# A change to a kernel

A Trainium2 kernel in raw Bass. Each change is traced through the code before it is run; then its result is given, and at the end why.

## The inputs

From the reference program:

~~~python
D_MODEL = 1024
BATCH = 1
SEQ = 256
DEPTH = 1
HG_HEADS = 4
HG_KDIM = 128
HG_VDIM = 128
HG_WIDTH = HG_HEADS * HG_KDIM
CHUNK = 32
LRU_WIDTH = 512
LRU_BLOCKS = 8
LRU_BLOCK_DIM = LRU_WIDTH // LRU_BLOCKS
CONV_WIDTH = 4
LRU_C = 8.0
D_MIX = HG_WIDTH + LRU_WIDTH
D_IN = 4 * HG_WIDTH + 2 * LRU_WIDTH
D_FF = -(-8 * D_MODEL // (3 * 256)) * 256
EPS = 1e-6
D_MIX_2 = D_MODEL
HEAD_DIM = 64
RET_WIDTH = D_MIX_2 // 2
SB_WIDTH = D_MIX_2 - RET_WIDTH
N_RET_HEADS = RET_WIDTH // HEAD_DIM
N_SB_HEADS = SB_WIDTH // HEAD_DIM
RET_CHUNK = 128
SB_BLOCK = 128
ROPE_BASE = 10000.0
IN_COLS = 4 * RET_WIDTH + 3 * SB_WIDTH
N_KEYS = 128
N_EXPERTS = N_KEYS * N_KEYS
PEER_HEADS = 8
PEER_TOPK = 16
PEER_QDIM = 256
PEER_HALF = PEER_QDIM // 2
PEER_BLOCK = 128
_drawn_inputs = setup_inputs
def setup_inputs(seed=0):
    out = dict(first_inputs(seed))
    for name, value in second_inputs(seed + 1).items():
        if name != "x":
            out[name + "_2"] = value
    return out
def setup_inputs(seed=0):
    import zlib
    import numpy as np
    out = dict(_drawn_inputs(seed))
    spreads = {}
    factors = {'hg_norm_w': 3.828,
     'lru_ba': 38.463,
     'lru_bx': 24.39,
     'sb_q_gain_2': 2.954,
     'sb_k_gain_2': 2.955,
     'ffn_norm_w': 3.146}
    for name, (base, spread) in spreads.items():
        noise = np.random.default_rng([zlib.crc32(name.encode()), seed]).standard_normal(out[name].shape)
        drawn = base * np.exp(spread * noise) if base else spread * noise
        out[name] = __import__('jax').numpy.asarray(drawn.astype(out[name].dtype))
    for name, factor in factors.items():
        out[name] = (out[name] * factor).astype(out[name].dtype)
    return out
~~~

## The kernel

This version passes the check below. Parts that the changes do not touch are left out, as marked.

~~~python
import math
from contextlib import ExitStack
import numpy as np
import concourse.bass as bass
from concourse import mybir
ALU = mybir.AluOpType
ACT = mybir.ActivationFunctionType
F32 = mybir.dt.float32
F32R = mybir.dt.float32r
U32 = mybir.dt.uint32
I32 = mybir.dt.int32
AX_X = mybir.AxisListType.X
T = 256
D = 1024
KD = D // 128
# ... lines 16 to 75 left out
    def up(self, name):
        self.n += 1
        assert self.value.setdefault(name, self.n) == self.n, name
        return self.sem, 1
    def at(self, name):
        return self.sem, self.value.get(name, 1)
# ... lines 82 to 100 left out
def build(nc, xT, vecs, cst, decay, pos, w_in, w_out, w_gu, w_down, ada, w_in2, w_out2, w_q, w_iv, w_sv, w_rv, subk, lru_w,
          peer, out):
    ctx = ExitStack()
    with ctx:
# ... lines 105 to 114 left out
        arena = sb("arena", 14 * 1024)
# ... lines 116 to 123 left out
        xn = sb("xn", 2048)
# ... lines 125 to 129 left out
        rstd = sb("rstd", 512)
# ... lines 131 to 134 left out
        bcu = sb("bcu", 16, U32)
        abu = sb("abu", 32, U32)
        pb = [ctx.enter_context(nc.psum_tensor(f"pb{i}", [128, 512], F32)) for i in range(8)]
        def blk(i, n=1024):
            return arena[:, i * 1024:i * 1024 + n]
        def v3(ap, m):
            return ap.rearrange("p (n m) -> p n m", m=m)
# ... lines 142 to 152 left out
        xk = lambda k: one_(xn, k)
        hi_of = lambda k: one_(xhi, k)
        lo_of = lambda k: one_(xlo, k)
        ah_of = lambda j: one_(ahi, j % 4)
# ... lines 157 to 163 stand in the diff
        s_row = [sem(f"s_row{i}") for i in range(16)]
        HI, LOV, USED = (Steps(sem(n)) for n in ("s_hi_split", "s_rest_split", "s_unit_used"))
        XHI, XLO, GHI, GLO = (Steps(sem(n)) for n in ("s_x_hi", "s_x_rest", "s_glu_hi", "s_glu_rest"))
        PN, AN, VN = (Steps(sem(n)) for n in ("s_pe_norm", "s_act_norm", "s_dve_norm"))
# ... lines 168 to 173 left out
        PQ, AQ, VQ = (Steps(sem(n)) for n in ("s_pe_query", "s_act_query", "s_dve_query"))
        VT, VTI = Steps(sem("s_dve_topk")), Steps(sem("s_dve_ids"))
        AE = Steps(sem("s_act_gate"))
        VD, AD, PU = (Steps(sem(n)) for n in ("s_dve_dots", "s_act_weights", "s_pe_rows"))
        VO = Steps(sem("s_dve_out"))
        ALL = [HI, LOV, USED, XHI, XLO, GHI, GLO, PN, AN, VN, PH, AH, VH, PL, AL, VL, PG, AG, VG, PM, AM, VM, PS, AS, VS,
               PR, AR, VR, PQ, AQ, VQ, VT, VTI, AE, VD, AD, PU, VO]
        units, place, nth, before, last, groups = [], [], [], [], {}, []
        def unit(src, where=None):
# ... lines 183 to 228 left out
        at = len(units) + len(units) % 2
# ... lines 230 to 274 left out
        sub = [subk_sb[:, 0:1024], subk_sb[:, 1024:2048]]
        r1, r2 = one_(rstd, 0), one_(rstd, 1)
        rq2, rk2, sbq, sbk, rv, sv, rgs = (blk(i) for i in range(7))
        scR = [arena[:, 7 * 1024 + i * 384:7 * 1024 + (i + 1) * 384] for i in range(4)]
        w9 = 9 * 1024 - 512
        az, be, st = ([arena[:, w9 + (4 * a + i) * 384:w9 + (4 * a + i + 1) * 384] for i in range(4)] for a in range(3))
        raw, tmp, yr, ys = sq[:, 0:1024], sq[:, 1024:2048], xn[:, 0:1024], xn[:, 1024:2048]
        SC = [blk(0, 2048), blk(2, 2048)]
        h2t, x2t, g2b = [blk(4), blk(5)], sq[:, 0:1024], subk_sb[:, 0:1024]
        pk = arena[:, 8 * 1024:11 * 1024]
        dgr = [arena[:, 11 * 1024 + i * 128:11 * 1024 + (i + 1) * 128] for i in range(8)]
        gated_out = blk(2)
        xg = [arena[:, 2 * 1024 + 129 * k:2 * 1024 + 129 * (k + 1)] for k in range(KD)]
        rtok, ws = small[:, 0:1], small[:, 2:4]
        qry = [sq[:, 0:512], sq[:, 512:1024]]
        dg = sq[:, 1024:2048]
        f32c = lambda o, n: pk[:, o:o + n]
        tsv, tif, abf, iab = f32c(0, 32), f32c(32, 32), f32c(64, 32), f32c(96, 32)
        bsv, nb, ssum = f32c(128, 16), f32c(144, 1), f32c(145, 1)
        sc2 = f32c(160, 256)
        cand, cand2 = f32c(416, 256), f32c(672, 256)
        eq = f32c(928, 512)
        gts, aa, ae, ex = f32c(1440, 256), f32c(1696, 256), f32c(1952, 256), f32c(2208, 256)
# ... lines 298 to 308 stand in the diff
        def sq_slot(k):
            return 0 if k == 0 else 2 + (k - 1) % 6
        def diag(ap):
            return bass.AP(ap.tensor, ap.offset, [ap.ap[0], [256, 2], [1, 128]])
        where = {}
# ... lines 314 to 331 left out
        def pe(e):
            freed_at = {}
            turn, ring = [0], [[0, 1, 2, 3]]
            def bank(until, i=None):
                if i is None:
                    i = ring[0][turn[0] % len(ring[0])]
                    turn[0] += 1
                if freed_at.get(i) is not None:
                    st_, name = freed_at[i]
                    e.wait_ge(*st_.at(name))
                freed_at[i] = until
                return i
# ... lines 344 to 397 left out
            def sums(name, keep, until):
# ... lines 399 to 401 left out
                e.wait_ge(*VN.at((name, "part", 6)))
# ... lines 403 to 406 left out
            def plain_sums():
                b = where["x1"] = bank((AN, "x1ln"))
                e.wait_ge(*VN.at(("x1", "part", 2)))
                e.matmul(pb[b][:, 0:T], c_("ones"), x1s[:, 0:T], start=True, stop=True).then_inc(*PN.up("x1"))
            def residual(us8, name, steps_, between):
                bs = []
                def first(i):
# ... lines 414 to 493 left out
            for gi in range(2):
                for i in range(2):
# ... lines 496 to 503 left out
                    mm.then_inc(*PL.up("gates" if gi == 1 and i == 1 else ("gates", gi, i)))
# ... lines 505 to 703 left out
            for i in range(4):
                bank((VN, ("wo2", 2 * i + 1, 0)), outs[i])
# ... lines 706 to 708 left out
            for i in range(2):
                bank((AN, ("t1gate", 4 * i + 3)), 6 + i)
            def first_query(ks):
                for k in ks:
                    e.wait_ge(*VN.at(("n3", "xg", k)))
                    for j in range(2):
                        if k == 0:
                            e.wait_ge(*landed(U_wq[j]))
                        mm = e.matmul(pb[where["qry", 0, 0]][:, j * 129:(j + 1) * 129], slot(U_wq[j])[:, kc(k)], xg[k],
# ... lines 718 to 724 stand in the diff
            e.matmul(pb[b][:, 0:128], c_("ones"), sq[:, 0:128], start=True, stop=False)
            e.wait_ge(*AN.at(("n3", "sq", 7)))
            e.matmul(pb[b][:, 0:128], c_("ones"), one_(sq, sq_slot(7))[:, 0:128], start=False, stop=True).then_inc(*PN.up(("n3", 0)))
            first_query(range(4, 8))
            b = where["rtok"] = bank((AN, "rtok"))
            e.wait_ge(*AN.at(("n3", "rstd", 0)))
            e.matmul(pb[b][:, 0:1], rstd[:, 0:128], c_("ident")[:, 0:1], start=True, stop=True).then_inc(*PN.up("rtok"))
# ... lines 732 to 734 left out
            def query_tile(h, tile):
                b = where["qry", h, tile] = bank((AQ, ("qry", h, tile)))
                for k in range(KD):
                    e.wait_ge(*AN.at(("n3", "full", k, tile)))
                    for j in range(2):
                        u = U_wq[2 * h + j]
                        if k == 0 and tile == 0:
                            e.wait_ge(*landed(u))
                        mm = e.matmul(pb[b][:, j * 128:(j + 1) * 128], slot(u)[:, kc(k)], xk(k)[:, tile * 128:(tile + 1) * 128],
                                      start=k == 0 and j == 0, stop=k == KD - 1, skip_group_check=True)
                        if k == KD - 1 and tile == 1:
                            mm.then_inc(*USED.up(u))
                        elif k == KD - 1 and j == 1:
                            mm.then_inc(*PQ.up(("qry", h)))
            def query_half(h, j):
                if j == 0:
                    where["qry", h] = bank((AQ, ("qry", h)))
                u = U_wq[2 * h + j]
                e.wait_ge(*landed(u))
                for k in range(KD):
                    mm = e.matmul(one_(pb[where["qry", h]], j), slot(u)[:, kc(k)], xk(k), start=k == 0, stop=k == KD - 1)
# ... lines 756 to 765 stand in the diff
                        mm = e.matmul(pb[b][:, (2 * i + p) * 128:(2 * i + p + 1) * 128],
                                      qry[h % 2][:, p * T + tile * 128:p * T + tile * 128 + 128],
                                      sub[h // 4][:, c * 128:(c + 1) * 128], start=True, stop=True)
                mm.then_inc(*PQ.up(("SC",) + name))
            def turned(src, tile, name):
                for g in range(2):
                    b = bank((AQ, (name, g)))
# ... lines 773 to 775 left out
                    mm.then_inc(*PQ.up((name, g)))
            def gate_rows():
                for g in range(2):
                    b = bank((AQ, ("g2b", g)))
                    where["g2b", g] = b
                    for n in range(4):
                        k = 4 * g + n
                        e.wait_ge(*VQ.at(("dg", k)))
                        mm = e.matmul(pb[b][:, n * 128:(n + 1) * 128], c_("ones"), dg[:, k * 128:(k + 1) * 128], start=True, stop=True)
                    mm.then_inc(*PQ.up(("g2b", g)))
            def add_rows(i):
                for col in GR[i]:
                    tile = col // 128
                    o = rows_at[row_of[col][0]]
                    begin, end = col % 128 == 0, col % 128 == 127
                    if begin:
                        bank((VO, (tile, 0)), 4 + 2 * tile)
                        bank((VO, (tile, 1)), 5 + 2 * tile)
                    e.wait_ge(s_row[row_of[col][0]], row_of[col][1])
                    e.wait_ge(*AD.at(("dg", col)))
                    mm = e.matmul(pb[4 + 2 * tile][:, :], dgr[col % 8], o[:, 1024:1536], start=begin, stop=end)
                    if end:
# ... lines 798 to 804 stand in the diff
            turned(xk, 0, ("h2t", 0))
            for i in (2, 3):
                second_out(i, range(4, 8))
            for i in range(4):
                second_out(i, range(4))
            def second_sums():
                b = where["n3", 1] = bank((AN, ("n3", "ln", 1)))
                e.wait_ge(*AN.at(("n3", "squares")))
                for k in range(KD):
# ... lines 814 to 841 stand in the diff
            def split(new):
                for u in new:
                    if nsplit[u] >= WS:
# ... lines 845 to 850 left out
            def square(name, k):
                if k == 7:
                    e.wait_ge(*VN.at((name, "part", 1)))
# ... lines 854 to 859 left out
            def inv_root(name):
                e.wait_ge(*AN.at((name, "ln")))
                e.activation(one_(rstd, 0), one_(stdt, 0), ACT.Exp, scale=-0.5).then_inc(*AN.up((name, "rstd")))
            def x_hi(name, shift=None):
                for k in range(KD):
                    e.wait_ge(*VN.at((name, "xn", k)))
# ... lines 866 to 872 left out
            def residual(us8, name, between):
# ... lines 874 to 878 left out
                for i in range(4):
# ... lines 880 to 882 left out
                    for j in range(2):
                        e.wait_ge(*VN.at((name, 2 * i + j)))
# ... lines 885 to 944 left out
            for gi, (dst, bias) in enumerate(((ff, "ba"), (lf, "bx"))):
# ... lines 946 to 949 left out
                for i in range(2):
                    e.wait_ge(*PL.at("gates" if gi == 1 and i == 1 else ("gates", gi, i)))
# ... lines 952 to 987 left out
            def hg_norm():
                for hp in range(2):
# ... lines 990 to 994 left out
                    e.activation(half(rstd, 0), half(stdt, 0), ACT.Exp, scale=-0.5).then_inc(*AH.up(("hr", hp)))
# ... lines 996 to 1026 left out
            for i in range(4):
                for n in (2 * i, 2 * i + 1):
                    e.wait_ge(*VN.at(("dn", n)))
# ... lines 1030 to 1032 left out
            e.activation(r2, one_(stdt, 0), ACT.Exp, scale=-0.5).then_inc(*AN.up(("n2", "rstd")))
# ... lines 1034 to 1088 left out
            for i in range(2):
                e.dma_start(sub[i], subk[:, i * 1024:(i + 1) * 1024]).then_inc(s_sub, 16)
# ... lines 1091 to 1148 left out
            def n3_root(tile):
                cols = slice(tile * 128, (tile + 1) * 128)
                e.wait_ge(*PN.at(("n3", tile)))
                e.activation(stdt[:, cols], pb[where["n3", tile]][:, 0:128], ACT.Ln, scale=1.0 / D, bias=c_("eps")).then_inc(*AN.up(("n3", "ln", tile)))
                e.wait_ge(*AN.at(("n3", "ln", tile)))
                if tile == 0:
                    e.activation(rstd[:, 256:384], stdt[:, cols], ACT.Exp, scale=0.5).then_inc(*AN.up("std"))
                e.activation(rstd[:, cols], stdt[:, cols], ACT.Exp, scale=-0.5).then_inc(*AN.up(("n3", "rstd", tile)))
            for k in range(KD):
                if k == 7:
                    e.wait_ge(*VN.at(("n3", "part", 1)))
                e.wait_ge(*VN.at(("wo2", k, 0)))
                e.activation(one_(sq, sq_slot(k))[:, 0:128], hk(k)[:, 0:128], ACT.Square).then_inc(*AN.up(("n3", "sq", k)))
            n3_root(0)
            def shifted(tile):
                cols = slice(tile * 128, (tile + 1) * 128)
                for k in range(KD):
                    e.wait_ge(*VN.at(("n3", "xn", tile)))
                    e.activation(xk(k)[:, cols], xk(k)[:, cols], ACT.Identity, bias=mod[:, 24 + k:25 + k],
                                 scale=g2s[:, k:k + 1] if tile else 1.0).then_inc(*AN.up(("n3", "full", k, tile)))
# ... lines 1169 to 1172 left out
                                 scale=mod[:, 16 + n:17 + n]).then_inc(*AN.up(("t1gate", n)))
            def second_squares():
                e.wait_ge(*VN.at("t1"))
                e.activation(v3(sq[:, :], T)[:, :, 128:256], v3(hT[:, :], T)[:, :, 128:256], ACT.Square).then_inc(*AN.up(("n3", "squares")))
# ... lines 1177 to 1183 stand in the diff
                e.wait_ge(*USED.at(U_wq[2 * h + 1]))
                if h == 4:
                    e.wait_ge(*PQ.at(("SC", 2, 0)))
                    e.wait_ge(*PQ.at(("SC", 0, 1)))
                else:
                    e.wait_ge(*PQ.at({3: ("SC", 1, 1), 5: ("SC", 3), 6: ("SC", 2, 1), 7: ("SC", 5)}[h]))
                e.activation(qry[h % 2], pb[where["qry", h]][:, :], ACT.Copy).then_inc(*AQ.up(("qry", h)))
            def scores(h, tiles):
                name = (h,) if len(tiles) == 2 else (h, tiles[0])
                e.wait_ge(*PQ.at(("SC",) + name))
                for i, tile in enumerate(tiles):
                    a = e.activation(SC[tile][:, h * 256:(h + 1) * 256], pb[where[("SC",) + name]][:, i * 256:(i + 1) * 256], ACT.Copy)
                a.then_inc(*AQ.up(("SC",) + name))
            def turned(dst, name):
                for g in range(2):
                    e.wait_ge(*PQ.at((name, g)))
                    e.activation(dst[:, g * 512:(g + 1) * 512], pb[where[name, g]][:, :], ACT.Copy).then_inc(*AQ.up((name, g)))
            def choose(n):
                e.wait_ge(*VT.at((n, "nb")))
                if n == 0:
                    e.wait_ge(*AN.at("rtok"))
                e.activation(ex[:, n * 16:(n + 1) * 16], bsv, ACT.Exp, bias=nb, scale=1.0 if n else rtok,
                             accum_out=ssum).then_inc(*AE.up(n))
            def prepare(i):
                e.wait_ge(*VD.at(("dot", GR[i][-1])))
                cols = slice(GR[i].start, GR[i].stop)
                e.activation(ae[:, cols], aa[:, cols], ACT.Gelu).then_inc(*AD.up(("gelu", i)))
                e.wait_ge(*VD.at(("act", i)))
                for col in GR[i]:
                    if col >= 8:
                        e.wait_ge(*PU.at(("row", col - 8)))
                    e.activation(dgr[col % 8], c_("ident"), ACT.Copy, scale=ae[:, col:col + 1]).then_inc(*AD.up(("dg", col)))
            def finish(tile):
                for g in range(2):
                    gsl = slice(g * 512, (g + 1) * 512)
                    e.wait_ge(*VO.at((tile, "x", g)))
                    e.dma_start(out[tile * 128:(tile + 1) * 128, gsl], x2t[:, gsl]).then_inc(s_out, 16)
            shifted(0)
            e.wait_ge(*PN.at("rtok"))
            e.activation(rtok, pb[where["rtok"]][:, 0:1], ACT.Copy).then_inc(*AN.up("rtok"))
            query_tile(1, 0)
# ... lines 1225 to 1269 stand in the diff
                for u in new:
                    e.wait_ge(*HI.at(u))
                    e.tensor_tensor(lo_w(u), slot(u), hi_w(u).bitcast(F32), SUB).then_inc(*LOV.up(u))
# ... lines 1273 to 1275 left out
            def part(name, k):
# ... lines 1277 to 1279 left out
                if k > 1:
                    e.wait_ge(*VN.at((name, "part", k - 1)))
                a1, o = one_(sq, 0), one_(sq, sq_slot(k))
                e.tensor_tensor(a1, a1, o, ADD).then_inc(*VN.up((name, "part", k)))
            def normed(name, scale, rs, shift=None):
# ... lines 1285 to 1291 left out
                e.wait_ge(*AN.at((name, "rstd")))
                for k in range(KD):
                    e.scalar_tensor_tensor(out=xk(k), in0=hk(k), scalar=scale(k), in1=rs, op0=MUL, op1=MUL).then_inc(*VN.up((name, "xn", k)))
# ... lines 1295 to 1297 left out
            def residual(us8, name, between, gate=None):
# ... lines 1299 to 1304 left out
                for i in range(4):
# ... lines 1306 to 1309 left out
                    for j in range(2):
                        k = 2 * i + j
                        o = one_(pb[where[name, i]], j)
                        if gate is None:
                            e.tensor_tensor(hk(k), hk(k), o, ADD).then_inc(*VN.up((name, k)))
                        else:
                            e.scalar_tensor_tensor(out=hk(k), in0=o, scalar=gate(k), in1=hk(k), op0=MUL, op1=ADD).then_inc(*VN.up((name, k)))
# ... lines 1317 to 1393 left out
            e.tensor_tensor(v3(sf, CH), bl, v3(bb, CH), SUB).then_inc(*VH.up("d"))
# ... lines 1395 to 1412 left out
            for tile in range(2):
                e.wait_ge(*PH.at(("sc", tile)))
                e.copy_predicated(v3(half(scT, tile), 128), hgm, v3(pb[6 + tile][:, :], 128)).then_inc(*VH.up(("sc", tile)))
# ... lines 1416 to 1423 left out
                    e.tensor_copy(Sof(1), pb[b][:, :]).then_inc(*VH.up(("S", 1)))
# ... lines 1425 to 1518 left out
            def sums_of_32(half_):
                e.wait_ge(*VM.at(("turned", half_)))
                e.tensor_reduce(red[:, 96 * half_:96 * half_ + 96], v3(acct, 32), AX_X, ADD).then_inc(*VM.up(("red", half_)))
# ... lines 1522 to 1555 left out
            for i in range(4):
                e.wait_ge(*(PG.at(("dn", i)) if i < 3 else USED.at(U_dn[NF - 1])))
                for n_ in (2 * i, 2 * i + 1):
                    e.tensor_tensor(hk(n_), hk(n_), one_(pb[4 + i], n_ % 2), ADD).then_inc(*VN.up(("dn", n_)))
# ... lines 1560 to 1565 left out
            def scale_x1():
                e.wait_ge(*AN.at("r1"))
                for k in range(KD):
                    e.scalar_tensor_tensor(out=hk(k), in0=hk(k), scalar=vc("fin", k), in1=r1, op0=MUL, op1=MUL).then_inc(*VN.up(("x1", k)))
# ... lines 1570 to 1606 left out
            def rope_turn(name, dst, i):
                e.wait_ge(*AR.at((name, "raw", i)))
                e.tensor_tensor(v3(half(dst, i), T), v3(half(raw, i), T), cb, MUL).then_inc(*VR.up((name, "cos", i)))
                e.wait_ge(*VR.at((name, "cos", i)))
                e.wait_ge(*PR.at((name, "rot", i)))
                e.tensor_tensor(v3(half(raw, i), T), v3(pb[where[name, "rot", i]][:, :], T), sb_, MUL).then_inc(*VR.up((name, "sin", i)))
# ... lines 1613 to 1640 left out
            for i, n_ in enumerate((1024, 512, 256)):
                e.wait_ge(*(VN.at(("x1", "part", i - 1)) if i else AN.at(("x1", "sq", 1))))
                e.tensor_tensor(x1s[:, 0:n_], x1s[:, 0:n_], x1s[:, n_:2 * n_], ADD).then_inc(*VN.up(("x1", "part", i)))
# ... lines 1644 to 1694 left out
            for k in range(KD):
                e.wait_ge(*VN.at(("x1", k)))
            def n3_part(k):
                e.wait_ge(*AN.at(("n3", "sq", k)))
                if k:
                    if k > 1:
                        e.wait_ge(*VN.at(("n3", "part", k - 1)))
                    e.tensor_tensor(sq[:, 0:128], sq[:, 0:128], one_(sq, sq_slot(k))[:, 0:128], ADD).then_inc(*VN.up(("n3", "part", k)))
            e.tensor_copy(arena[:, 2 * 1024 + 128:2 * 1024 + 8 * 129:129], mod[:, 24:32]).then_inc(*VN.up(("n3", "shift")))
            for n in range(KD):
                e.wait_ge(*PR.at(("wo2", n // 2)))
                e.scalar_tensor_tensor(out=hk(n)[:, 0:128], in0=pb[where["wo2"][n // 2]][:, (n % 2) * 128:(n % 2 + 1) * 128],
                                       scalar=mod[:, 16 + n:17 + n], in1=hk(n)[:, 0:128], op0=MUL, op1=ADD).then_inc(*VN.up(("wo2", n, 0)))
                if n:
# ... lines 1709 to 1724 stand in the diff
                e.tensor_tensor(h1, h1, v3(gated_out, 128), ADD).then_inc(*VN.up("t1"))
            def second_norm():
                e.wait_ge(*AN.at(("n3", "rstd", 1)))
                e.tensor_tensor(v3(xn[:, :], T)[:, :, 128:256], v3(hT[:, :], T)[:, :, 128:256],
                                rstd[:, 128:256].unsqueeze(1).broadcast_to([128, 8, 128]), MUL).then_inc(*VN.up(("n3", "xn", 1)))
            def top16(src, tmp_, vals, idx, *name):
                e.max(vals[:, 0:8], src).then_inc(*VT.up((*name, "max")))
                e.wait_ge(*VT.at((*name, "max")))
                e.max_index(idx[:, 0:8], vals[:, 0:8], src).then_inc(*VT.up((*name, "index")))
                e.match_replace(tmp_, vals[:, 0:8], src, NEG).then_inc(*VT.up((*name, "rest")))
                e.wait_ge(*VT.at((*name, "rest")))
                e.max(vals[:, 8:16], tmp_).then_inc(*VT.up((*name, "max2")))
                e.wait_ge(*VT.at((*name, "max2")))
# ... lines 1738 to 1752 stand in the diff
            def pair_up(n):
                e.wait_ge(*VT.at((n, 1, "index2")))
# ... lines 1755 to 1805 stand in the diff
            def gates(n):
                e.wait_ge(*AE.at(n))
# ... lines 1808 to 1816 stand in the diff
                o = rows_at[s][:, 0:1024]
                e.wait_ge(s_row[s], v)
                if col % 128 == 0:
                    for g in range(2):
                        e.wait_ge(*AQ.at((("h2t", tile), g)))
                e.tensor_tensor_reduce(o, o, h2t[tile], 1.0, 0.0, MUL, ADD, aa[:, col:col + 1]).then_inc(*VD.up(("dot", col)))
            def weigh(i):
                cols = slice(GR[i].start, GR[i].stop)
                e.wait_ge(*AD.at(("gelu", i)))
                e.wait_ge(*VT.at((GR[i].start // 16, "gates")))
                e.tensor_tensor(ae[:, cols], ae[:, cols], gts[:, cols], MUL).then_inc(*VD.up(("act", i)))
# ... lines 1828 to 1836 stand in the diff
                    e.wait_ge(*(PU.at(("half", tile)) if g == 0 else PU.at(("row", 128 * tile + 127))))
                    e.wait_ge(*AQ.at(("g2b", g)))
                    if tile == 0 and g == 0:
                        e.wait_ge(*PQ.at(("g2b", 1)))
                    if tile:
                        e.wait_ge(*VO.at((0, "x", g)))
                    e.tensor_tensor(dg[:, gsl], pb[4 + 2 * tile + g][:, :], g2b[:, gsl], MUL).then_inc(*VO.up((tile, g)))
# ... lines 1844 to 1874 stand in the diff
            free += [(place[U_wo2[2 * i]] // 2, (USED.at(U_wo2[2 * i + 1]),)) for i in range(4)]
            after = {GR[i - 1][-1]: h for i, h in second_at.items()} | {GR[i - 1][-1]: h for i, (h, j) in query_at.items() if j}
            uses = [0] * len(rows_at)
            for col in range(256):
                s, until = free.pop(0)
                uses[s] += 1
                row_of[col] = (s, 16 * uses[s])
                if col == 0:
                    e.wait_ge(*VTI.at("half"))
                elif col == 8 or col % 16 == 0:
                    e.wait_ge(*VTI.at(col // 16))
                for step in until:
                    e.wait_ge(*step)
                e.indirect_dma_start(rows_at[s], None, peer,
                                     bass.IndirectOffsetOnAxis(ap=idsb[:, col:col + 1], axis=0)).then_inc(s_row[s], 16)
                free.append((s, (PU.at(("row", col)),)))
                if col in after:
                    h = after[col]
# ... lines 1893 to 1965 left out
~~~

## The check

Each version is built for the chip and then run in the instruction-level simulator with its race detector on. The run must end, and the outputs must be finite and agree with the reference within bounds. A version can fail by a data race, a semaphore race, a deadlock, NaN or inf, wrong values, a read of memory that it has not written, or a refusal by the build. The simulator fills memory that was never written with NaN and refuses most reads of bytes that still belong to an earlier tile.

## Change 1, to the kernel above

~~~diff
--- before.py
+++ after.py
@@ -157,7 +157,7 @@
         al_of = lambda j: one_(alo, j % 4)
         kc = lambda k: slice(k * 128, (k + 1) * 128)
         MUL, ADD, SUB, MAX, MIN = ALU.mult, ALU.add, ALU.subtract, ALU.max, ALU.min
-        LNEXP, SIGM = "natural_log_exp_and_others", "sigmoid_and_others"
+        LNEXP, SIGM, GELU = "natural_log_exp_and_others", "sigmoid_and_others", "gelu_and_others"
         s_x = [sem(f"s_x{i}") for i in range(4)]
         s_cst, s_cst2, s_vec, s_pos, s_sub, s_out = (sem(n) for n in ("s_cst", "s_cst2", "s_vec", "s_pos", "s_sub", "s_out"))
         s_slot = [sem(f"s_slot{i}") for i in range(SLOTS + 8)]
@@ -298,11 +298,13 @@
         rows_at = [ring_sb[:, p * 2048:(p + 1) * 2048] for p in range(SLOTS // 2)] + [blk(6, 2048), xn[:, :]]
         rows_at += [whi_rows[:, i * 1024:(i + 2) * 1024] for i in range(0, WS, 2)] + [x_rows[:, i * 2048:(i + 1) * 2048] for i in range(2)]
         rows_at += [blk(12, 2048)]
-        GR = [range(0, 2), range(2, 4)] + [range(i, i + 4) for i in range(4, 248, 4)] + [range(i, i + 1) for i in range(248, 256)]
+        GR = [range(i, i + 2) for i in range(0, 8, 2)] + [range(i, i + 4) for i in range(8, 240, 4)]
+        GR += [range(i, i + 2) for i in range(240, 244, 2)] + [range(i, i + 1) for i in range(244, 256)]
         NB = len(GR)
-        second_at = {3: 0, 4: 1, 9: 2}
-        query_at = {5: (3, 0), 6: (3, 1)} | {4 * h - 9 + j: (h, j) for h in range(4, 8) for j in range(2)}
-        choose_at = {4: 2, 9: 3} | {4 * n - 5: n for n in range(4, 16)}
+        second_at = {4: 0, 5: 1, 10: 2}
+        query_at = {6: (3, 0), 7: (3, 1)} | {4 * h - 8 + j: (h, j) for h in range(4, 8) for j in range(2)}
+        piece_at = {c + j: (n, j) for n, c in [(2, 16), (3, 28)] + [(n, 16 * n - 24) for n in range(4, 16)] for j in range(8)}
+        choose_at = {7: 2, 10: 3} | {4 * n - 3: n for n in range(4, 16)}
         NS = 4
         def Sof(c):
             return Sst[:, (c % NS) * 512:(c % NS + 1) * 512]
@@ -718,7 +720,7 @@
                                       start=k == 0 and j == 0, stop=k == KD - 1, skip_group_check=True)
                 if ks[-1] == KD - 1:
                     mm.then_inc(*PQ.up(("qry", 0)))
-            where["qry", 0, 0] = bank((VQ, ("qry", 0, 0)))
+            where["qry", 0, 0] = bank((VQ, ("qry", 0, 0, 1)))
             first_query(range(4))
             b = where["n3", 0] = bank((AN, ("n3", "ln", 0)))
             e.wait_ge(*VN.at(("n3", "part", 6)))
@@ -756,10 +758,8 @@
                 mm.then_inc(*USED.up(u))
             def scores(h, tiles):
                 name = (h,) if len(tiles) == 2 else (h, tiles[0])
-                b = where[("SC",) + name] = bank((VT, (h, 1, "max2")) if name == (0, 0) else (AQ, ("SC",) + name))
-                if h == 0 and tiles[0] == 0:
-                    e.wait_ge(s_sub, 32)
-                e.wait_ge(*(VQ if name == (0, 0) else AQ).at(("qry",) + name))
+                b = where[("SC",) + name] = bank((AQ, ("SC",) + name))
+                e.wait_ge(*AQ.at(("qry",) + name))
                 for i, tile in enumerate(tiles):
                     for p in range(2):
                         c = (2 * h + p) % 8
@@ -798,7 +798,13 @@
                         mm.then_inc(*PU.up(("half", tile)))
                     e.matmul(pb[5 + 2 * tile][:, :], dgr[col % 8], o[:, 1536:2048], start=begin,
                              stop=end).then_inc(*PU.up(("row", col)))
-            scores(0, (0,))
+            for p in range(2):
+                b = where["first", p] = bank((VT, (0, p, "max2")))
+                if p == 0:
+                    e.wait_ge(s_sub, 32)
+                e.wait_ge(*VQ.at(("qry", 0, 0, p)))
+                e.matmul(pb[b][:, 0:128], qry[0][:, p * T:p * T + 128], sub[0][:, p * 128:(p + 1) * 128], start=True,
+                         stop=True).then_inc(*PQ.up(("SC", 0, 0, p)))
             rest()
             query_tile(1, 0)
             scores(1, (0,))
@@ -814,28 +820,28 @@
                     mm = e.matmul(pb[b][:, 0:128], c_("ones"), one_(sq, k)[:, 128:256], start=k == 0, stop=k == KD - 1)
                 mm.then_inc(*PN.up(("n3", 1)))
             for i in range(NB + 1):
-                if i == 60:
+                if i == 61:
                     keep_clock(10)
                 if i:
                     add_rows(i - 1)
                 if i == 1:
                     query_tile(2, 0)
+                    second_sums()
                 if i == 2:
-                    second_sums()
                     scores(2, (0,))
-                if i - 2 in second_at:
-                    scores(second_at[i - 2], (1,))
-                if i - 2 in query_at and query_at[i - 2][1]:
-                    scores(query_at[i - 2][0], (0, 1))
+                if i - 1 in second_at:
+                    scores(second_at[i - 1], (1,))
+                if i - 1 in query_at and query_at[i - 1][1]:
+                    scores(query_at[i - 1][0], (0, 1))
                 if i in second_at:
                     query_tile(second_at[i], 1)
                 if i in query_at:
                     query_half(*query_at[i])
-                if i == 10:
+                if i == 11:
                     turned(xk, 1, ("h2t", 1))
-                if i == 13:
+                if i == 14:
                     gate_rows()
-                if i in (28, 60):
+                if i in (29, 61):
                     turned(hk, i // 32, ("x2t", i // 32))
         def act(e):
             la = Lookahead(groups)
@@ -1177,7 +1183,7 @@
             def query_tile(h, tile):
                 e.wait_ge(*(USED.at(U_wq[2 * h + 1]) if tile else PQ.at(("qry", h))))
                 if h == 2:
-                    e.wait_ge(*PQ.at(("SC", 4) if tile else ("SC", 0, 0)))
+                    e.wait_ge(*PQ.at(("SC", 4) if tile else ("SC", 0, 0, 1)))
                 e.activation(v3(qry[h % 2], T)[:, :, tile * 128:(tile + 1) * 128], v3(pb[where["qry", h, tile]][:, 0:256], 128),
                              ACT.Copy).then_inc(*AQ.up(("qry", h, tile)))
             def query(h):
@@ -1225,45 +1231,48 @@
             scores(1, (0,))
             turned(h2t[0], ("h2t", 0))
             choose(0)
+            e.preload_act_table_set(GELU)
             second_gate(range(4))
             for i in range(NB + 1):
-                if i == 2:
-                    n3_root(1)
+                if i in choose_at:
+                    choose(choose_at[i])
                 if i < NB:
                     prepare(i)
                 if i == 0:
                     second_gate(range(4, 8))
+                    second_squares()
                 if i == 1:
+                    query_tile(2, 0)
+                if i == 2:
+                    e.preload_act_table_set(LNEXP)
                     choose(1)
-                    query_tile(2, 0)
-                    second_squares()
-                if i == 2:
+                    n3_root(1)
+                    e.preload_act_table_set(GELU)
                     scores(2, (0,))
+                if i == 3:
                     shifted(1)
-                if i - 3 in second_at:
-                    scores(second_at[i - 3], (1,))
-                if i - 3 in query_at and query_at[i - 3][1]:
-                    scores(query_at[i - 3][0], (0, 1))
                 if i - 1 in second_at:
-                    query_tile(second_at[i - 1], 1)
+                    scores(second_at[i - 1], (1,))
                 if i - 1 in query_at and query_at[i - 1][1]:
-                    query(query_at[i - 1][0])
-                if i in choose_at:
-                    choose(choose_at[i])
-                if i == 10:
+                    scores(query_at[i - 1][0], (0, 1))
+                if i in second_at:
+                    query_tile(second_at[i], 1)
+                if i in query_at and query_at[i][1]:
+                    query(query_at[i][0])
+                if i == 11:
                     turned(h2t[1], ("h2t", 1))
-                if i == 13:
+                if i == 14:
                     for g in range(2):
                         e.wait_ge(*PQ.at(("g2b", g)))
                         e.activation(g2b[:, g * 512:(g + 1) * 512], pb[where["g2b", g]][:, :], ACT.Copy).then_inc(*AQ.up(("g2b", g)))
-                if i == 28:
+                if i == 29:
                     e.wait_ge(*PQ.at(("SC", 7)))
                     turned(x2t, ("x2t", 0))
-                if i == 60:
+                if i == 61:
                     e.wait_ge(s_out, 32)
                     turned(x2t, ("x2t", 1))
-                if i in (33, NB):
-                    finish(0 if i == 33 else 1)
+                if i in (34, NB):
+                    finish(0 if i == 34 else 1)
         def dve(e):
             la = Lookahead(groups)
             def split(new):
@@ -1709,16 +1718,16 @@
                     n3_part(n - 1)
                 e.wait_ge(*VN.at(("wo2", n, 0)))
                 e.tensor_scalar(xg[n][:, 0:128], hk(n)[:, 0:128], g2s[:, n:n + 1], None, MUL).then_inc(*VN.up(("n3", "xg", n)))
-            e.wait_ge(*AN.at(("n3", "rstd", 0)))
-            e.wait_ge(*VN.at(("n3", "xg", 7)))
-            e.tensor_tensor(v3(xn[:, :], T)[:, :, 0:128], v3(arena[:, 2 * 1024:2 * 1024 + 8 * 129], 129)[:, :, 0:128],
-                            rstd[:, 0:128].unsqueeze(1).broadcast_to([128, 8, 128]), MUL).then_inc(*VN.up(("n3", "xn", 0)))
             e.wait_ge(*AN.at("std"))
             e.wait_ge(*PQ.at(("qry", 0)))
             for j in range(2):
                 q = pb[where["qry", 0, 0]][:, j * 129:(j + 1) * 129]
                 e.scalar_tensor_tensor(out=qry[0][:, j * T:j * T + 128], in0=rstd[:, 256:384], scalar=q[:, 128:129], in1=q[:, 0:128],
-                                       op0=MUL, op1=ADD).then_inc(*VQ.up(("qry", 0, 0) if j else ("qry", 0, 0, "first")))
+                                       op0=MUL, op1=ADD).then_inc(*VQ.up(("qry", 0, 0, j)))
+            e.wait_ge(*AN.at(("n3", "rstd", 0)))
+            e.wait_ge(*VN.at(("n3", "xg", 7)))
+            e.tensor_tensor(v3(xn[:, :], T)[:, :, 0:128], v3(arena[:, 2 * 1024:2 * 1024 + 8 * 129], 129)[:, :, 0:128],
+                            rstd[:, 0:128].unsqueeze(1).broadcast_to([128, 8, 128]), MUL).then_inc(*VN.up(("n3", "xn", 0)))
             def second_add():
                 e.wait_ge(*AN.at(("t1gate", 7)))
                 h1 = v3(hT[:, :], T)[:, :, 128:256]
@@ -1738,15 +1747,14 @@
                 e.max_index(idx[:, 8:16], vals[:, 8:16], tmp_).then_inc(*VT.up((*name, "index2")))
             def best_of_list(n, p):
                 tile, h = n // 8, n % 8
-                if p == 0:
-                    if n == 0:
-                        e.wait_ge(*PQ.at(("SC", 0, 0)))
-                    elif tile == 0:
+                if n == 0:
+                    e.wait_ge(*PQ.at(("SC", 0, 0, p)))
+                if p == 0 and n:
+                    if tile == 0:
                         e.wait_ge(*AQ.at(("SC", h) if h >= 3 else ("SC", h, 0)))
-                    if n:
-                        e.wait_ge(*VT.at((n - 1, "gates")))
-                        e.wait_ge(*VTI.at(n - 1))
-                s = SC[tile][:, (2 * h + p) * 128:(2 * h + p + 1) * 128] if n else pb[where["SC", h, 0]][:, p * 128:(p + 1) * 128]
+                    e.wait_ge(*VT.at((n - 1, "gates")))
+                    e.wait_ge(*VTI.at(n - 1))
+                s = SC[tile][:, (2 * h + p) * 128:(2 * h + p + 1) * 128] if n else pb[where["first", p]][:, 0:128]
                 if p:
                     e.wait_ge(*VT.at((n, 0, "index2")))
                 top16(s, sc2[:, 0:128], tsv[:, p * 16:p * 16 + 16], tiu[:, p * 16:p * 16 + 16], n, p)
@@ -1755,51 +1763,74 @@
                 e.tensor_copy(tif, tiu[:, :]).then_inc(*VT.up((n, "tif")))
                 e.tensor_tensor(v3(cand, 16), tsv[:, 0:16].unsqueeze(2).broadcast_to([128, 16, 16]),
                                 tsv[:, 16:32].unsqueeze(1).broadcast_to([128, 16, 16]), ADD).then_inc(*VT.up((n, "cand")))
-            def best_of_pairs(n):
+            def best_first(n):
                 e.wait_ge(*VT.at((n, "cand")))
-                e.wait_ge(*AE.at(n - 1))
-                top16(cand, cand2, bsv, bcu[:, :], n, "best")
-                e.wait_ge(*VT.at((n, "best", "index2")))
-                e.tensor_scalar(nb, bsv[:, 0:1], -1.0, None, MUL).then_inc(*VT.up((n, "nb")))
-            def experts(n):
-                best_of_list(n, 0)
-                best_of_list(n, 1)
-                pair_up(n)
                 if n:
-                    best_of_pairs(n)
-                    decode(n, 0, 16)
-                    return
-                e.wait_ge(*VT.at((n, "cand")))
+                    e.wait_ge(*AE.at(n - 1))
                 e.max(bsv[:, 0:8], cand).then_inc(*VT.up((n, "best", "max")))
                 e.wait_ge(*VT.at((n, "best", "max")))
                 e.max_index(bcu[:, 0:8], bsv[:, 0:8], cand).then_inc(*VT.up((n, "best", "index")))
-                e.wait_ge(*VT.at((n, "best", "index")))
-                decode(n, 0, 8)
                 e.match_replace(cand2, bsv[:, 0:8], cand, NEG).then_inc(*VT.up((n, "best", "rest")))
+            def best_second(n):
                 e.wait_ge(*VT.at((n, "best", "rest")))
                 e.max(bsv[:, 8:16], cand2).then_inc(*VT.up((n, "best", "max2")))
                 e.wait_ge(*VT.at((n, "best", "max2")))
                 e.max_index(bcu[:, 8:16], bsv[:, 8:16], cand2).then_inc(*VT.up((n, "best", "index2")))
-                e.wait_ge(*VT.at((n, "best", "index2")))
-                e.wait_ge(*AN.at("rtok"))
-                e.tensor_scalar(nb, bsv[:, 0:1], rtok, -1.0, MUL, MUL).then_inc(*VT.up((n, "nb")))
-                decode(n, 8, 16)
+                if n == 0:
+                    e.wait_ge(*AN.at("rtok"))
+                    e.tensor_scalar(nb, bsv[:, 0:1], rtok, -1.0, MUL, MUL).then_inc(*VT.up((n, "nb")))
+                else:
+                    e.tensor_scalar(nb, bsv[:, 0:1], -1.0, None, MUL).then_inc(*VT.up((n, "nb")))
+            def first_choice():
+                best_of_list(0, 0)
+                best_of_list(0, 1)
+                pair_up(0)
+                best_first(0)
+                e.wait_ge(*VT.at((0, "best", "index")))
+                decode(0, 0, 8)
+                best_second(0)
+                e.wait_ge(*VT.at((0, "best", "index2")))
+                decode(0, 8, 16)
+                gates(0)
+            def piece(n, j):
+                if j < 2:
+                    best_of_list(n, j)
+                elif j == 2:
+                    pair_up(n)
+                elif j == 3:
+                    best_first(n)
+                elif j == 4:
+                    best_second(n)
+                elif j == 5:
+                    e.wait_ge(*VT.at((n, "best", "index2")))
+                    marks(n, 0, 16)
+                elif j == 6:
+                    numbers(n, 0, 16)
+                else:
+                    gates(n)
             def decode(n, a, b):
-                m = b - a
-                part_, two = slice(a, b), lambda ap: ap.rearrange("p (a s) -> p a s", a=2)[:, :, a:b]
+                marks(n, a, b)
+                numbers(n, a, b)
+            def two(ap, a, b):
+                return ap.rearrange("p (a s) -> p a s", a=2)[:, :, a:b]
+            def marks(n, a, b):
+                m, part_ = b - a, slice(a, b)
                 e4 = eq[:, 0:32 * m].rearrange("p (a s m) -> p a s m", a=2, m=16)
                 e.tensor_scalar(abu[:, a:b], bcu[:, part_], 4, None, ALU.logical_shift_right).then_inc(*VT.up((n, a, "row")))
                 e.tensor_scalar(abu[:, 16 + a:16 + b], bcu[:, part_], 15, None, ALU.bitwise_and).then_inc(*VT.up((n, a, "col")))
                 e.wait_ge(*VT.at((n, a, "col")))
-                e.tensor_copy(two(abf), two(abu[:, :])).then_inc(*VT.up((n, a, "abf")))
+                e.tensor_copy(two(abf, a, b), two(abu[:, :], a, b)).then_inc(*VT.up((n, a, "abf")))
                 e.wait_ge(*VT.at((n, a, "abf")))
                 e.tensor_tensor(e4, c_("iota").unsqueeze(1).unsqueeze(1).broadcast_to([128, 2, m, 16]),
-                                two(abf).unsqueeze(3).broadcast_to([128, 2, m, 16]), ALU.is_equal).then_inc(*VT.up((n, a, "eq")))
+                                two(abf, a, b).unsqueeze(3).broadcast_to([128, 2, m, 16]), ALU.is_equal).then_inc(*VT.up((n, a, "eq")))
+            def numbers(n, a, b):
+                m = b - a
+                e4 = eq[:, 0:32 * m].rearrange("p (a s m) -> p a s m", a=2, m=16)
                 e.wait_ge(*VT.at((n, a, "eq")))
                 e.tensor_tensor(e4, e4, tif.rearrange("p (a m) -> p a m", a=2).unsqueeze(2).broadcast_to([128, 2, m, 16]),
                                 MUL).then_inc(*VT.up((n, a, "pick")))
                 e.wait_ge(*VT.at((n, a, "pick")))
-                e.tensor_reduce(two(iab), e4, AX_X, ADD).then_inc(*VT.up((n, a, "iab")))
+                e.tensor_reduce(two(iab, a, b), e4, AX_X, ADD).then_inc(*VT.up((n, a, "iab")))
                 e.wait_ge(*VT.at((n, a, "iab")))
                 e.scalar_tensor_tensor(out=idsb[:, n * 16 + a:n * 16 + b], in0=iab[:, a:b], scalar=128.0, in1=iab[:, 16 + a:16 + b],
                                        op0=MUL, op1=ADD).then_inc(*VTI.up(n if b == 16 else "half"))
@@ -1808,9 +1839,6 @@
                 e.reciprocal(ssum, ssum).then_inc(*VT.up((n, "inv")))
                 e.wait_ge(*VT.at((n, "inv")))
                 e.tensor_scalar(gts[:, n * 16:(n + 1) * 16], ex[:, n * 16:(n + 1) * 16], ssum, None, MUL).then_inc(*VT.up((n, "gates")))
-            def choose(n):
-                experts(n)
-                gates(n)
             def dot(col):
                 tile = col // 128
                 s, v = row_of[col]
@@ -1828,9 +1856,10 @@
             def prepare(i):
                 for col in GR[i]:
                     dot(col)
-                weigh(i)
-                if i in choose_at:
-                    choose(choose_at[i])
+                    if col == GR[i][-1]:
+                        weigh(i)
+                    if col in piece_at:
+                        piece(*piece_at[col])
             def finish(tile):
                 for g in range(2):
                     gsl = slice(g * 512, (g + 1) * 512)
@@ -1844,31 +1873,39 @@
                     e.wait_ge(*VO.at((tile, g)))
                     e.wait_ge(*AQ.at((("x2t", tile), g)))
                     e.tensor_tensor(x2t[:, gsl], x2t[:, gsl], dg[:, gsl], ADD).then_inc(*VO.up((tile, "x", g)))
-            choose(0)
+            first_choice()
             best_of_list(1, 0)
             dot(0)
             best_of_list(1, 1)
             dot(1)
             pair_up(1)
             weigh(0)
-            best_of_pairs(1)
+            best_first(1)
             dot(2)
+            best_second(1)
+            second_add()
             dot(3)
-            decode(1, 0, 16)
             weigh(1)
-            second_add()
+            dot(4)
+            e.wait_ge(*VT.at((1, "best", "index2")))
+            marks(1, 0, 16)
+            dot(5)
+            weigh(2)
+            numbers(1, 0, 16)
+            dot(6)
+            second_norm()
+            dot(7)
+            weigh(3)
             gates(1)
-            for i in range(2, NB + 1):
+            for i in range(4, NB + 1):
                 if i < NB:
                     prepare(i)
-                if i == 2:
-                    second_norm()
-                if i == 11:
+                if i == 12:
                     e.wait_ge(*PN.at(("n3", 1)))
                     for k in range(KD):
                         e.tensor_scalar(dg[:, k * 128:(k + 1) * 128], c_("ident"), mod[:, 40 + k:41 + k], None, MUL).then_inc(*VQ.up(("dg", k)))
-                if i in (33, NB):
-                    finish(0 if i == 33 else 1)
+                if i in (34, NB):
+                    finish(0 if i == 34 else 1)
         def pool(e):
             through = (VN.at(("wo2", 0, 0)),)
             free = [(SLOTS // 2, through), (SLOTS // 2 + 7, through), (SLOTS // 2 + 6, (USED.at(U_rg[3]),))]
~~~

### Trace

1. The hunks in order.
- Names: adds `GELU = "gelu_and_others"`.
- Groups: new `GR`, `second_at`, `query_at`, `piece_at`, `choose_at`.
- PE: the free name of `("qry",0,0)`'s bank becomes `("qry",0,0,1)`. `scores` loses its special case. Head 0, tile 0 becomes two matmuls into two banks, `where["first", p]`. The loop shifts by one and `second_sums` moves to i=1.
- ACT: new preloads, `choose` ahead of `prepare`, `second_squares` at i=0, `n3_root(1)` at i=2, `shifted(1)` at i=3.
- DVE: the query add moves ahead of the `xn` product; the choice is cut into `piece`s; the opening sequence is rewritten.

2. Groups by hand. Indices 0..3 cover columns 0..7 in twos. `range(8, 240, 4)` gives 58 groups, 4..61. Then come 62 and 63 (240..243) and 64..75 (244..255). NB = 76, with no gap. For 4 <= i <= 61, group i covers 4i-8 to 4i-5, where the old one covered 4i-4 to 4i-1, so the loop constants rise by one.
Does the gather engine see different columns? `after` uses `GR[i-1][-1]`. `second_at` gives 7, 11, 31 and `query_at` gives 19, 27, 43 and so on. The old maps give GR[2]=7, GR[3]=11, GR[8]=31, GR[5]=19: identical. The slot releases stay at the same columns.

3. First scores. DVE writes both halves of `qry[0]` with `VQ.up(("qry", 0, 0, j))`. PE waits `VQ.at(("qry", 0, 0, p))`, reads `qry[0][:, p*T:p*T+128]` and `sub[0][:, p*128:...]` (the old c = p), and raises `("SC",0,0,p)`. `best_of_list` waits that name for each p and reads 128 columns of `where["first", p]`.
Can a bank be reused while DVE reads it? It is freed at `(0, p, "max2")`. The score bank is read by max, max_index and match_replace. All three raise VT before max2, which waits for "rest". The count covers them.
ACT's overwrite in `query_tile(2,0)` waits `("SC", 0, 0, 1)`, the later matmul. The old PQ name `("SC",0,0)` has no printed user left; the left-out lines cannot be checked.

4. The moved `xn` product. It still waits `rstd` and `xg 7`. Could `xg` be overwritten by `second_gate` into `blk(2)` first? ACT runs `shifted(0)` before that, and it waits `VN.at(("n3","xn",0))`. The early query write into `sq[:, 0:128]` overlaps the tile-0 sum. It waits "std", which ACT raises after `PN.at(("n3", 0))`, so PE has read the sum. PE's first scores no longer depend on `xn`, and nothing in the product waits for them.

5. The opening as a possible cycle.
- ACT i=0: `prepare(0)`, `second_gate(4..7)`, `second_squares`, which waits "t1".
- DVE reaches `second_add` after `weigh(0)`, `best_first(1)` (waits AE 0, from `choose(0)` before the loop), `dot(2)` and `best_second(1)`. It waits `t1gate 7`, which ACT has issued by then.
- PE i=1: `add_rows(0)`, `query_tile(2, 0)`, `second_sums` (waits the squares). ACT i=1: `prepare(1)` needs dot 3, which follows `second_add`; then the copy of query (2,0).
- ACT i=2: `prepare(2)` needs dot 5 and weigh 2. `choose(1)` needs `(1,"nb")`, already past. `n3_root(1)` needs PE's second sums from i=1.
- DVE `second_norm` after dot 6 needs `rstd 1` from that `n3_root(1)`. ACT has asked for nothing beyond weigh 2 there. `scores(2,(0,))` needs PE i=2: `add_rows(1)` and ACT's earlier copy.
- ACT i=3: `prepare(3)` needs dot 7 and weigh 3, after `second_norm`; then `shifted(1)`. PE i=4's `query_tile(0,1)` needs it.
The chain always steps forward, so no cycle.

6. Do the squares harm the queries? They write columns 128..255 of each 256-column slot; the tile-0 queries sit in columns 0..127 of slots 0 to 3. The first tile-1 query is written by ACT at i=4, after `n3_root(1)` waited for the sums that read the squares. Closed.

7. Pieces against choices. For n >= 4, pieces sit at columns 16n-24 to 16n-17. "nb" is raised at 16n-20, first column of group 4n-3; ACT runs `choose(n)` at i = 4n-3 before `prepare`. DVE gets there having needed only gelu 4n-4. `gates(n)` follows `weigh(4n-3)`, whose gelu ACT issues after `choose(n)`. n=2: 16..23, nb at 20, group 7. n=3: 28..35, nb at 32, group 10. n=15: 216..223, group 57. Group 4n+2 first needs gates n, and gates n lies in group 4n-3 (7 and 10 for n=2, 3, needed at 10 and 14). Each closes.

8. Inputs of the lists. Head 3 at column 28 (group 9) waits `AQ ("SC",3)`: PE and ACT produce it at i=8 after query half (3,1) at 7. Head 4: column 40, group 12, against i=10. Heads 5, 6, 7: groups 16, 20, 24 against 14, 18, 22. Tile 1 starts at column 104 with no AQ wait of its own, but head 7's wait covers the earlier counts, `("SC",2,1)` at i=11 included.

9. Small buffers across split pieces. Could `bsv` or `nb` change while ACT reads them? `best_first(n)` waits `AE.at(n - 1)` before either is rewritten. `ssum` is rewritten by `choose(n)` after "nb", which follows the previous gates on VT. `eq`, `tif` and `abu` pass from `marks` to `numbers` under `(n, a, "eq")`; the next list waits `VTI.at(n - 1)`. `two(ap, a, b)` gets its bounds at every printed call.

10. Banks. One extra turn of the ring moves later users by one. With ring 0..3 and no bank taken in left-out `rest()`, scores 0 and 1 take the last bank and the first query's. The two `h2t` turns then need max2 of lists 0 and 1, which DVE reaches before `gates(0)`. At i=8, scores(3) follows SC(0,1), copied at i=5; at i=11, the turns follow qry 4 (i=9) and SC 4 (i=10). `bank` waits for whatever its printed record names.

11. Loop tail. `prepare(i)` waits row col-8: `prepare(5)` needs rows 4..7, from `add_rows(3)` at PE i=4. `prepare(64)` needs row 236, group 61, PE i=62. Column 127 is in group 33, so `finish(0)` at 34 finds `add_rows(33)` at PE i=34. `61 // 32` is 1 and `29 // 32` is 0, the right tiles.

12. Tables. The Trainium skill's ScalarE activation page says a function missing from the active set gives wrong values without a fault, and that the back end normally places a load before every activation that needs one. `choose(1)` and `n3_root(1)` run under LNEXP, which holds exp and ln. Later `choose` calls use Exp after GELU with no printed preload, and rely on that automatic load. Gelu and Exp already alternated in the loop before this change, without preloads. How `preload_act_table_set` is lowered is not printed.

13. Weighing. No cycle or unguarded access was found. The riskiest new access is DVE reading the two first-score banks, closed by `e.wait_ge(*PQ.at(("SC", 0, 0, p)))` and the max2 release. The residue is unseen users of renamed steps and the preload. The forecast is a pass.

Verdict before the run: it passes the check (chance of passing: 83 in 100).

### Result

The version passed the check. It also gave the right result on a Trainium2 chip.

## Why change 1 passed

A near version failed with a data race:

~~~text
PsumBankConflict: PSUM bank conflict (core 0): DVE READ(pb3) and the earlier PE WRITE(pb3) both use PSUM bank 3, partitions 0-31, and nothing orders them: the earlier instruction is PE instruction #3234 and engine DVE is only synchronized with PE instructions through #3215.
Prior Instruction I-10037 :  PE Matmult wait:S[s_act_norm]>=47 out=[dt.float32@pb3_set:[[512, 128], [1, 128]]] in=[dt.float32@xn_set+256:[[2048, 128], [1, 128]], dt.float32@ring_sb_set+12416:[[16384, 128], [1, 128]]] start_tensor_calc=False stop_tensor_calc=False tile_size=(128, 128) tile_position=(0, 0) 
[cut]
~~~

From that version to this one:

~~~diff
--- before.py
+++ after.py
@@ -800,5 +800,5 @@
                              stop=end).then_inc(*PU.up(("row", col)))
             for p in range(2):
-                b = where["SC", 0, p] = bank((VT, (0, p, "max2")))
+                b = where["first", p] = bank((VT, (0, p, "max2")))
                 if p == 0:
                     e.wait_ge(s_sub, 32)
@@ -1755,5 +1755,5 @@
                     e.wait_ge(*VT.at((n - 1, "gates")))
                     e.wait_ge(*VTI.at(n - 1))
-                s = SC[tile][:, (2 * h + p) * 128:(2 * h + p + 1) * 128] if n else pb[where["SC", 0, p]][:, 0:128]
+                s = SC[tile][:, (2 * h + p) * 128:(2 * h + p + 1) * 128] if n else pb[where["first", p]][:, 0:128]
                 if p:
                     e.wait_ge(*VT.at((n, 0, "index2")))
~~~

It could most easily have broken in the build-time dictionary `where`. PE's printed code stores each bank number, and DVE's later function looks it up. `scores(0, (1,))` has `name = (0, 1)` and stores `where[("SC",) + name]`, that is `where["SC", 0, 1]`. The first-choice loop stores its two banks under `b = where["first", p] = bank((VT, (0, p, "max2")))`, so nothing printed replaces them.

The near version used `where["SC", 0, p]`. For p = 1 the later `scores(0, (1,))` overwrote the entry, so DVE's list took that call's bank, while its wait `PQ.at(("SC", 0, 0, p))` still spoke of the first-choice score matmul. The message fits: DVE reads pb3 with PE known only through #3215, while PE #3234 writes pb3 from `xn` and `ring_sb`. Those operands are a tile-0 query matmul, likely of `query_tile(1, 0)`. If the ring still holds four banks and the left-out `rest()` and `second_out` take none of them, the ring gives that query and `scores(0, (1,))` the same bank. The two differing lines replace the key on both sides.

The rule comes from the code: one key holds one bank, the last stored. The conflict comes from the message, and the Trainium skill's PSUM page has the same hazard on the chip.

The trace in hindsight. The forecast was right. Step 3 decided it: it paired PE's write of `where["first", p]`, DVE's wait and read, and the max2 release. It did not test the new key against `where[("SC",) + name]` in `scores`, whose tile-1 call for head 0 makes `("SC", 0, 1)`; that is the near version's fault, so the reasons are only partly complete. Step 13 named the right access but credits only the wait and the release, which the near version also had.

Recounted, two details are false, and neither changes a conclusion. Step 9 passes `tif` and `abu` from `marks` to `numbers`, but `tif` is written by `pair_up`, the printed code reads `abu` only in `marks`, and of the three only `eq` passes between them. Step 11 takes rows 4..7 from `add_rows(3)`, but rows 4 and 5 come from `add_rows(2)` at PE i=3. The other group, piece and row numbers of steps 2, 7, 8 and 11 hold. Step 10 rested on the left-out `rest()`, and steps 3 and 12 on unseen users and an unprinted preload; the pass, and for the preload the right result on the chip, settle these for this version.

To carry over. When a change adds an entry to a build-time dictionary that another engine's code reads later, list every key that existing helpers form, tuples joined from parts included, and check that none equals the new key.
